# A change to a kernel

A Trainium2 kernel in Tile. Each change is traced through the code before it is run; then its result is given, and at the end why.

## The inputs

From the reference program:

~~~python
D_MODEL = 1024
BATCH = 1
SEQ = 256
DEPTH = 2
N_HEADS = 8
N_KV_HEADS = 2
HEAD_DIM = 64
ATTN_WIDTH = N_HEADS * HEAD_DIM
KV_WIDTH = N_KV_HEADS * HEAD_DIM
WINDOW = 128
ROT_DIM = HEAD_DIM // 4
ROPE_THETA = 500000.0
HGRN_HEADS = 4
HGRN_HEAD_DIM = 128
HGRN_WIDTH = HGRN_HEADS * HGRN_HEAD_DIM
CHUNK = 64
NORM_EPS = 1e-6
MASK_VALUE = -1e30
SPLITS = (ATTN_WIDTH, KV_WIDTH, KV_WIDTH, ATTN_WIDTH,
          HGRN_WIDTH, HGRN_WIDTH, HGRN_WIDTH, HGRN_WIDTH,
          D_MODEL, D_MODEL)
IN_WIDTH = 2 * ATTN_WIDTH + 2 * KV_WIDTH + 4 * HGRN_WIDTH + 2 * D_MODEL
DEPTH_2 = 1
N_ATT_HEADS = 8
ATT_WIDTH = N_ATT_HEADS * HEAD_DIM
Q_BLOCK = 128
CONV_WIDTH = 512
CONV_K = 3
N_GROUPS = 4
EXPERTS_PER_GROUP = 4
N_EXPERTS = N_GROUPS * EXPERTS_PER_GROUP
TOP_K_IN_GROUP = 2
D_EXPERT = 256
PLE_DIM = 256
EPS = 1e-6
NEG_INF = -1e30
PROJ_SIZES = (ATT_WIDTH, ATT_WIDTH, ATT_WIDTH, N_ATT_HEADS,
              CONV_WIDTH, CONV_WIDTH, CONV_WIDTH, D_MODEL, D_MODEL)
def setup_inputs(seed=0):
    out = dict(first_inputs(seed))
    for name, value in second_inputs(seed + 1).items():
        if name != "x":
            out[name + "_2"] = value
    return out
def setup_inputs(seed=0):
    import zlib
    import numpy as np
    out = dict(_drawn_inputs(seed))
    spreads = {}
    factors = {'attn_sinks': 8.0,
     'lb_logits': 6.515,
     'q_norm_g_2': 3.968,
     'k_norm_g_2': 4.785,
     'b_rg_2': 3.176,
     'b_re_2': 21.435,
     'ple_norm_g_2': 6.364}
    for name, (base, spread) in spreads.items():
        noise = np.random.default_rng([zlib.crc32(name.encode()), seed]).standard_normal(out[name].shape)
        drawn = base * np.exp(spread * noise) if base else spread * noise
        out[name] = __import__('jax').numpy.asarray(drawn.astype(out[name].dtype))
    for name, factor in factors.items():
        out[name] = (out[name] * factor).astype(out[name].dtype)
    return out
~~~

## The kernel

This version passes the check below. Parts that the changes do not touch are left out, as marked.

~~~python
from contextlib import ExitStack, contextmanager
from collections import deque
import numpy as np
import concourse.bass as bass
import concourse.tile as tile
from concourse import mybir
F32 = mybir.dt.float32
F32R = mybir.dt.float32r
I32 = mybir.dt.int32
AF = mybir.ActivationFunctionType
OP = mybir.AluOpType
AX = mybir.AxisListType
PSUM = bass.MemoryType.PSUM
SEQ = 256
DM = 1024
KT = DM // 128
EPS = 1e-6
NEG = -1e30
LEVELS = (1, 2, 4, 8, 16, 32)
NL = len(LEVELS)
NG, EG = 4, 4
NE = NG * EG
NP = NE // 2
CAP = 64
ENGINES = (mybir.EngineType.PE, mybir.EngineType.DVE, mybir.EngineType.Activation, mybir.EngineType.Pool, mybir.EngineType.SP)
# ... lines 26 to 28 left out
    cols, at = [], {}
    def put(name, arr):
        arr = np.asarray(arr, np.float32).reshape(128, -1)
        at[name] = (sum(c.shape[1] for c in cols), arr.shape[1])
        cols.append(arr)
# ... lines 34 to 49 left out
    def __init__(self):
        self.parts, self.units, self.off = [], [], 0
    def add(self, tag, arr):
        arr = np.ascontiguousarray(arr).reshape(128, -1)
        self.units.append((tag, self.off, arr.shape[1]))
        self.parts.append(arr.reshape(-1))
        self.off += arr.size
    def rows(self, tag, m):
        k, n = m.shape
        per = min(2048 // n, k // 128)
        m = m.reshape(k // (128 * per), per, 128, n).transpose(0, 2, 1, 3)
        for u in m:
            self.add(tag, u)
    def cols(self, tag, m):
        k, n = m.shape
        w = 1024 // (k // 128)
        m = m.reshape(k // 128, 128, n // (2 * w), 2, w).transpose(2, 1, 3, 0, 4)
        for u in m:
            self.add(tag, u)
def lay_out(w_in, w_up_attn, w_up_hgrn, w_out, w_in_2, w_out_att_2, w_out_conv_2, w_o_2,
# ... lines 70 to 100 left out
    ws.rows("ple", w_ple_2[0])
    for q in range(NP + 1):
        if q < NP:
            gu = [np.concatenate([w_gate_2[0, e], w_up_2[0, e]], 1) for e in (2 * q, 2 * q + 1)]
            for j in range(2):
# ... lines 106 to 116 left out
def ahead(g, n):
    tc = g.tc
    tc.cur_priority -= n
    g.off += n
    yield
    g.off -= n
    tc.cur_priority += n
def build(tc, h, units, at, n_keep, out):
    nc = tc.nc
    es = ExitStack()
    with es:
        g = Ctx()
        g.nc, g.tc, g.h, g.at = nc, tc, h, at
        g.off = 0
        g.wp = es.enter_context(tc.tile_pool(name="weights", bufs=1))
        g.keep = es.enter_context(tc.tile_pool(name="keep", bufs=1))
        g.acc = es.enter_context(tc.tile_pool(name="acc", bufs=4, space=PSUM))
        g.sm = es.enter_context(tc.tile_pool(name="sm", bufs=4, space=PSUM))
        g.units = units
        g.mid = es.enter_context(tc.tile_pool(name="mid", bufs=1))
        g.nt4 = 27
        start(g, n_keep)
        with tc.tile_pool(name="first", bufs=1) as pool:
            g.p = pool
            last = second_mix(g, *first_block(g))
        with tc.tile_pool(name="moe", bufs=1, reuse_waits="tile") as pool:
            g.p = pool
            ple_out(g, out, moe(g, last))
def bcast(ap, n=128):
    return bass.AP(tensor=ap.tensor, offset=ap.offset, ap=[[0, n]] + [list(x) for x in ap.ap])
class Stream:
    RAW = 3
    def __init__(self, g):
        self.g = g
        self.loaded = self.split = self.taken = 0
        self.raw, self.half = {}, {}
        self.n = 2 * len(g.units)
        self.done = set()
        self.low = 0
        self.bufs, self.slack = 9, 0
        self.behind = ()
        self.limit = self.n
        tags = [u[0] for u in g.units]
        self.plain0, self.plain1 = tags.index("gu"), tags.index("pg")
        self.used, self.limit = self.plain0, 2 * self.plain0
        self.pieces, self.kinds = {}, {}
        self.room, self.spare = deque(), {"raw": 0, "t4": 0}
    def give(self, *kinds):
        g = self.g
        self.room.extend(kinds)
        while self.room and self.loaded < self.plain1:
            i, kind = self.loaded, self.room.popleft()
            tag, off, w = g.units[i]
            src = g.h["w_all"][off:off + 128 * w].rearrange("(p c) -> p c", p=128)
            h = w // 2
            if kind == "t4":
                self.pieces[i] = [t4(g, "wx", F32, (128, 1040))[:, :h] for _ in range(2)]
                for c, t in enumerate(self.pieces[i]):
                    g.nc.sync.dma_start(out=t, in_=src[:, c * h:(c + 1) * h])
            else:
                if kind == "t8":
                    t = t8(g, "wx8", F32, (128, 2048))
                else:
                    t = g.wp.tile([128, 2080], F32, tag="raw", name="raw", bufs=3)
                g.nc.sync.dma_start(out=t[:, :w], in_=src)
                self.pieces[i] = t[:, :h], t[:, h:w]
            self.kinds[i] = kind
            self.loaded += 1
    def plain(self, tag, n):
        i = self.used
        assert self.g.units[i][0] == tag
        self.used += 1
        return [x.rearrange("p (k c) -> p k c", c=n) for x in self.pieces.pop(i)]
    def refill(self):
        done = [i for i in sorted(self.kinds) if i < self.used]
        self.give(*(k for k in map(self.kinds.pop, done) if k != "t8"))
        if self.loaded >= self.plain1:
            if self.split < 2 * self.plain1:
                self.split = self.low = self.taken = 2 * self.plain1
                self.limit, self.bufs = self.n, 8
            while self.room:
                self.spare[self.room.popleft()] += 1
            self.RAW = min(3, self.spare["raw"])
            self.load(self.plain1 + self.RAW)
            if self.behind:
                self.prepare(2 * self.plain1 + min(self.spare["t4"], 2 * self.spare["raw"]))
    def after(self, *ins):
        self.behind = [i.ins for i in ins]
    def load(self, upto):
        g = self.g
        while self.loaded < min(upto, len(g.units) if self.used > self.plain0 else self.plain0):
            tag, off, w = g.units[self.loaded]
            t = g.wp.tile([128, 2080], F32, tag="raw", name="raw", bufs=3)
            src = g.h["w_all"][off:off + 128 * w].rearrange("(p c) -> p c", p=128)
            if self.loaded:
                g.nc.sync.dma_start(out=t[:, :w], in_=src)
            else:
                for c in range(2):
                    s = slice(c * w // 2, (c + 1) * w // 2)
                    g.nc.sync.dma_start(out=t[:, s], in_=src[:, s])
            self.raw[self.loaded] = t
            self.loaded += 1
    def prepare(self, upto):
        g = self.g
        while self.split < min(upto, self.limit, self.low + self.bufs):
            i = self.split
            u, s = divmod(i, 2)
            self.load(u + self.RAW)
            w = g.units[u][2] // 2
            raw = self.raw[u][:, s * w:(s + 1) * w]
            hi = t4(g, "whi", F32R, (128, 1040))
            lo = t4(g, "wlo", F32R, (128, 1040))
            with ahead(g, -10), ExitStack() as es:
                for ins in self.behind:
                    es.enter_context(g.tc.issue_after(ins))
                a = g.nc.scalar.copy(hi[:, :w], raw)
                b = g.nc.vector.tensor_sub(lo[:, :w], raw, hi[:, :w].bitcast(F32))
            self.last = a, b
            self.half[i] = (hi, lo, w)
            if s:
                del self.raw[u]
            self.split += 1
    def pump(self):
        if self.split < self.low + self.bufs - self.slack:
            self.prepare(self.split + 1)
    def take(self, tag, n):
        i = self.taken
        assert self.g.units[i // 2][0] == tag, (tag, self.g.units[i // 2])
        self.taken += 1
        self.prepare(i + 1)
        hi, lo, w = self.half[i]
        v = lambda t: t[:, :w].rearrange("p (k c) -> p k c", c=n)
        return i, v(hi), v(lo)
    def free(self, i):
        self.done.add(i)
        del self.half[i]
        while self.low in self.done:
            self.low += 1
WAIT = object()
class Lazy:
    def __init__(self, make):
        self.make, self.tile = make, None
    def __call__(self):
        if self.tile is None:
            self.tile = self.make()
        return self.tile
class Act:
    def __init__(self, hi, lo, have=()):
        self.hi, self.lo, self.have = hi, lo, set(have)
class Filler:
    def __init__(self, g):
        self.g = g
        self.q = deque()
    def add(self, gen):
        self.q.append(gen)
        return gen
    def fill(self, n):
        with ahead(self.g, -self.g.off):
            return self.fill_now(n)
    def fill_now(self, n):
        done = 0
        while done < n and self.q:
            try:
                if next(self.q[0]) is WAIT:
                    break
                done += 1
                self.g.st.pump()
            except StopIteration:
                self.q.popleft()
        return done
    def until(self, gen):
        while gen in self.q:
            before = len(self.q)
            assert self.fill(1) or len(self.q) < before
    def all(self):
        self.fill(1 << 30)
        assert not self.q
def mm3(g, out, wl, wr, first, last):
    nc = g.nc
    (ah, al), (bh, bl) = wl, wr
    nc.tensor.matmul(out, ah, bh, start=first, stop=False)
    nc.tensor.matmul(out, ah, bl, start=False, stop=False)
    nc.tensor.matmul(out, al, bh, start=False, stop=last)
def rows_job(g, specs, act, n, nk=KT, per=None, tile_first=False):
    hT, lT = act.hi, act.lo
    per = per or max(1, min(1024 // n, nk // 2))
    nh = nk // per
    def part(t, ps, j, hi, lo):
        s = slice(t * 128, (t + 1) * 128)
        for k in range(per):
            kk = j * per + k
            mm3(g, ps[:, :n], (hT[:, kk, s], lT[:, kk, s]), (hi[:, k], lo[:, k]), kk == 0, kk == nk - 1)
    if tile_first:
        held = {}
        for t in range(2):
            for tag, evac in specs:
                ps = g.acc.tile([128, 512], F32, tag="acc", name="acc")
                for j in range(nh):
                    while t not in act.have:
                        yield WAIT
                    if t == 0:
# ... lines 318 to 326 left out
    else:
        for tag, evac in specs:
            while len(act.have) < 2:
                yield WAIT
            ps = [g.acc.tile([128, 512], F32, tag="acc", name="acc") for _ in range(2)]
# ... lines 332 to 345 left out
def cols_job(g, tag, act, ncol, evac, nk=KT):
    nc = g.nc
    w = 1024 // nk
    while len(act.have) < 2:
        yield WAIT
    hT, lT = act.hi, act.lo
    for c in range(ncol // 128):
        if c % 2 == 0:
            ps = g.acc.tile([128, 2, 256], F32, tag="acc", name="acc")
# ... lines 355 to 357 left out
        for k in range(nk):
            s = slice(o, o + 128)
            mm3(g, ps[:, c % 2], (hi[:, k, s], lo[:, k, s]), (hT[:, k], lT[:, k]),
                k == 0, k == nk - 1)
            if k == 3 and nk == 8:
                yield
        if (c + 1) * 128 % w == 0:
# ... lines 365 to 369 left out
def start(g, n_keep):
    nc, h = g.nc, g.h
    g.st = Stream(g)
    g.fl = Filler(g)
    g.x = [g.keep.tile([128, DM], F32, name=f"x{t}") for t in range(2)]
    g.const = g.keep.tile([128, n_keep], F32, name="const")
# ... lines 376 to 378 left out
    def c(name, n=0):
        o, k = g.at[name]
        return g.const[:, o:o + (n or k)]
    g.c = c
    g.half = g.keep.tile([128, 8], F32, name="half")
# ... lines 384 to 387 left out
def warm_up(g, n):
    ps = g.sm.tile([128, 512], F32, tag="s", name="warm")
    for i in range(n):
        g.nc.tensor.matmul(ps[:, 0:256], g.zero[:, 0:128], g.zero, start=True, stop=True)
def rsqrt_mean(g, out, ss, n, scale=1.0, eps=EPS):
    nc = g.nc
    nc.vector.tensor_scalar(out, ss, scale / n, eps * scale, op0=OP.mult, op1=OP.add)
    nc.gpsimd.tensor_tensor(out, out, g.half[:, :out.shape[-1]], op=OP.pow)
class MeanRoot:
    def __init__(self, g, x, scr, scale=1.0):
        self.g, self.x, self.scr, self.scale = g, x, scr, scale
        self.ss = g.p.tile([128, 2], F32, tag="ss", name="ss", bufs=2)
    def half(self, c):
        s = slice(c * 512, (c + 1) * 512)
        self.g.nc.scalar.activation(self.scr[:, s], self.x[:, s], AF.Square, accum_out=self.ss[:, c:c + 1])
    def end(self):
        g, ss = self.g, self.ss
        r = g.p.tile([128, 1], F32, tag="rs", name="rs", bufs=2)
        g.nc.vector.tensor_add(r, ss[:, 0:1], ss[:, 1:2])
        rsqrt_mean(g, r, r, DM, self.scale)
        return r
def norm_scale(g, x, wb, h, r, behind=None):
    nc = g.nc
    with g.tc.issue_after(behind.ins) if behind is not None else ExitStack():
        for c in range(2):
            s = slice(c * 512, (c + 1) * 512)
            nc.vector.scalar_tensor_tensor(h[:, s], x[:, s], r, wb[:, s], op0=OP.mult, op1=OP.mult)
def double_norm(g, x, wf, wb):
# ... lines 416 to 418 left out
    ss = g.p.tile([128, 2], F32, tag="ss2", name="ss2")
# ... lines 420 to 425 left out
    q = g.p.tile([128, 1], F32, tag="rs2", name="rs2")
# ... lines 427 to 436 left out
def split_to(g, hi, lo, src):
    return g.nc.scalar.copy(hi, src), g.nc.vector.tensor_sub(lo, src, hi.bitcast(F32))
def transpose_split(g, src, dst, t, b0, nb):
    nc = g.nc
    s = slice(t * 128, (t + 1) * 128)
    for b in range(b0, nb, 4):
        ps = g.sm.tile([128, 4, 128], F32, tag="s", name="tr")
        for k in range(4):
            nc.tensor.transpose(ps[:, k], src[:, (b + k) * 128:(b + k + 1) * 128], g.c("ident"))
        last = split_to(g, dst.hi[:, b:b + 4, s], dst.lo[:, b:b + 4, s], ps)
    if nb == dst.hi.shape[1]:
        dst.have.add(t)
    return last
def normed(g, wb, hT, before):
# ... lines 451 to 453 left out
    def squares(t):
        h[t] = t4(g, "h", shape=(128, DM))
        mr[t] = MeanRoot(g, g.x[t], h[t])
        for c in range(2):
            mr[t].half(c)
    def rest(t, fill, behind=None):
        norm_scale(g, g.x[t], wb, h[t], mr[t].end(), behind)
        for b in (0, 4):
            if fill:
                fl.fill((4 if b else 6) if t else 3)
            last = transpose_split(g, h[t], hT, t, b, b + 4)
        return last
# ... lines 466 to 480 left out
def load_row(g, tag, src, n=DM):
    t = g.p.tile([128, n], F32, tag=tag, name=tag, bufs=g.nwb if tag == "wb" else 1)
    g.nc.sync.dma_start(out=t, in_=bcast(src))
    return t
def first_setup(g):
    nc, h, p = g.nc, g.h, g.p
    n = g.at["ident"][1]
    nc.sync.dma_start(out=g.const[:, n:], in_=h["const"][:, n:g.const.shape[1]])
    o1 = g.at["masks"][0]
    e1 = o1 + g.at["masks"][1]
    g.masks = p.tile([128, NL, 128], F32, name="masks")
    nc.sync.dma_start(out=g.masks, in_=h["const"][:, o1:e1].rearrange("p (l t) -> p l t", t=128))
    g.hw = [load_row(g, f"hw{l}", h["hgrn_norm_w"][l], 128) for l in range(2)]
    g.sinks = [load_row(g, f"sinks{l}", h["attn_sinks"][l], 8) for l in range(2)]
def rope_tables(g):
    nc, h, k = g.nc, g.h, g.p
    pos = k.tile([128, 2], I32, name="pos")
    nc.sync.dma_start(out=pos, in_=h["positions"][0].rearrange("(t p) -> p t", p=128))
    freq = k.tile([128, 8], F32, name="freq")
# ... lines 500 to 502 left out
    posf = k.tile([128, 2], F32, name="posf")
    nc.vector.tensor_copy(posf, pos)
    ang = k.tile([128, 2, 2, 8], F32, name="ang")
    n = k.tile([128, 2, 8], F32, name="turns")
# ... lines 507 to 512 left out
    for c in (6.28125, 0.0019350051879882812, None):
        c = float(np.float32(rest)) if c is None else c
        nc.vector.scalar_tensor_tensor(si, n, -c, si, op0=OP.mult, op1=OP.add)
        rest -= c
    pi = float(np.nextafter(np.float32(np.pi), np.float32(0)))
    nc.vector.tensor_scalar(si, si, pi, -pi, op0=OP.min, op1=OP.max)
    nc.vector.scalar_tensor_tensor(co, si, -1.0, si, op0=OP.mult, op1=OP.max)
    nc.vector.tensor_scalar(co, co, -1.0, float(np.float32(np.pi / 2)), op0=OP.mult, op1=OP.add)
    nc.scalar.activation(ang, ang, AF.Sin)
    g.cos = [co[:, t] for t in range(2)]
    g.sin = [si[:, t] for t in range(2)]
def t2(g, name, dt=F32, shape=(128, 512)):
    return g.p.tile(list(shape), dt, tag="t2", name=name, bufs=g.nt2)
def t4(g, name, dt=F32, shape=(128, 4, 256)):
    return g.mid.tile(list(shape), dt, tag="t4", name=name, bufs=g.nt4)
class Pair:
    def __init__(self, g, name, dt=F32):
        self.lazy = Lazy(lambda: t4(g, name, dt, (128, 2, 512)))
    def __getitem__(self, t):
        return self.lazy()[:, t]
def t8(g, name, dt=F32, shape=(128, 8, 256)):
    return g.mid.tile(list(shape), dt, tag="t8", name=name, bufs=4)
def silu2(g, out, x, scr):
    g.nc.scalar.activation(scr, x, AF.Tanh, scale=0.5)
    g.nc.vector.scalar_tensor_tensor(out, scr, 1.0, x, op0=OP.add, op1=OP.mult)
def first_block(g):
    nc, h, p, fl = g.nc, g.h, g.p, g.fl
    g.nt2, g.nwb = 4, 2
    wb = load_row(g, "wb", h["norm_w"][0])
    nc.sync.dma_start(out=g.x[1], in_=h["x"][0, 128:256, :])
    last = None
    for l in range(2):
        last = first_layer(g, l, wb, last)
        wb = load_row(g, "wb", h["norm_w"][1] if l == 0 else h["final_norm_w"])
    return last, wb
def lower_bound(g):
    nc, h, p = g.nc, g.h, g.p
    e = t2(g, "lbe", shape=(128, 4, 128))[0:4, 0:2]
    m = g.lbr = p.tile([4, 128], F32, name="lbr")
# ... lines 552 to 561 left out
def spread_bound(g):
    nc = g.nc
    both = Pair(g, "lb")
    ps = g.sm.tile([128, 4, 128], F32, tag="s", name="lbp")
    for a in range(4):
        nc.tensor.matmul(ps[:, a], g.c("ident")[0:4, a:a + 1].to_broadcast([4, 128]), g.lbr, start=True, stop=True)
    ps = ps.rearrange("p a d -> p (a d)")
    nc.scalar.copy(both[0], ps)
    nc.vector.tensor_scalar(both[1], ps, -1.0, 1.0, op0=OP.mult, op1=OP.add)
    return both[0], both[1]
def first_layer(g, l, wb, last):
    nc, h, p, fl = g.nc, g.h, g.p, g.fl
    hT = Act(t8(g, "hTh", F32R), t8(g, "hTl", F32R))
    if l:
        lb, oml = spread_bound(g)
    sg, kin, v, gs = (Pair(g, n) for n in ("sg", "kin", "v", "gs"))
    qh = Lazy(lambda: t4(g, "qhT"))
    def evac_f(t, ps):
        nc.scalar.activation(sg[t], ps, AF.Sigmoid)
        nc.scalar.activation(kin[t], ps, AF.Sigmoid, scale=-1.0)
        if l:
            nc.vector.tensor_mul(sg[t], sg[t], oml)
            nc.vector.tensor_add(sg[t], sg[t], lb)
            nc.vector.tensor_mul(kin[t], kin[t], oml)
    def evac_qh(c, ps):
        s = qh()[:, 2 * c:2 * c + 2]
        silu2(g, s, ps, s)
    def evac_i(t, ps):
        nc.scalar.copy(v[t], ps)
    qk, va = {}, {}
    def evac_q(t, ps):
        qk[t] = p.tile([128, 10, 64], F32, tag="qk", name="qk", bufs=2)
        o = qk[t][:, 0:8, :].rearrange("p (j g) d -> p g j d", g=2)
        nc.scalar.activation(o, ps.rearrange("p (g j d) -> p g j d", g=2, d=64), AF.Copy, scale=0.125)
    def evac_kv(t, ps):
        va[t] = p.tile([128, 128], F32, tag="va", name="va", bufs=2)
        nc.scalar.copy(qk[t][:, 8:10, :], ps[:, 0:128].rearrange("p (g d) -> p g d", g=2))
        nc.scalar.copy(va[t], ps[:, 128:256])
    def evac_g(t, ps):
        silu2(g, gs[t], ps, gs[t])
        nc.vector.scalar_tensor_tensor(
            gs[t].rearrange("p (a d) -> p a d", d=128), gs[t].rearrange("p (a d) -> p a d", d=128), 0.5,
            g.hw[l].unsqueeze(1).to_broadcast([128, 4, 128]), op0=OP.mult, op1=OP.mult)
    zT = Lazy(lambda: t4(g, "zT"))
    def evac_z(c, ps):
        s = zT()[:, 2 * c:2 * c + 2]
        silu2(g, s, ps, s)
    gate = {w: [Pair(g, "gate") for _ in range(2)] for w in "ab"}
    def evac_gate(which):
        def f(c, ps):
            s = gate[which][c // 2][c % 2].rearrange("p (c t) -> p c t", c=2)
            nc.scalar.activation(s, ps, AF.Tanh, scale=0.5)
        return f
# ... lines 615 to 635 left out
    g.st.bufs, g.st.slack = 6, 1
# ... lines 637 to 642 left out
    g.st.bufs, g.st.slack = 8, 0
# ... lines 644 to 646 left out
def gate_of(gate, which, c):
    return gate[which][c // 2][c % 2].rearrange("p (c t) -> p c t", c=2)
def evac_b(g, gate):
    def f(c, ps):
        s = gate_of(gate, "b", c)
        g.nc.vector.scalar_tensor_tensor(s, s, 1.0, ps, op0=OP.add, op1=OP.mult)
    return f
def merge(g, aT, gate):
    nc, fl = g.nc, g.fl
    g.mT = Act(t8(g, "mTh", F32R), t8(g, "mTl", F32R))
    def evac_a(c, ps):
        s, m = gate_of(gate, "a", c), gate_of(gate, "b", c)
        nc.vector.scalar_tensor_tensor(s, s, 1.0, ps, op0=OP.add, op1=OP.mult)
        nc.vector.tensor_add(m, m, s)
        hi, lo = (x[:, 2 * c:2 * c + 2] for x in (g.mT.hi, g.mT.lo))
        nc.scalar.activation(hi, m, AF.Copy, scale=0.5)
        nc.vector.scalar_tensor_tensor(lo, m, 0.5, hi.bitcast(F32), op0=OP.mult, op1=OP.subtract)
    fl.add(cols_job(g, "upa", aT, 1024, evac_a, nk=4))
    fl.all()
def out_job(g, tag, order, held):
    nc = g.nc
    hT, lT = g.mT.hi, g.mT.lo
    for c, ts in order:
        ps = {t: g.acc.tile([128, 512], F32, tag="acc", name="acc") for t in ts}
# ... lines 671 to 686 left out
def project_out(g, tag, mixed=False):
    held = {}
    g.st.bufs, g.st.slack = 9, 0
    g.fl.all()
    if mixed:
        first, last = [(0, (0, 1)), (1, (0,))], [(1, (1,))]
    else:
        first, last = [(0, (0,)), (1, (0,))], [(0, (1,)), (1, (1,))]
    g.fl.add(out_job(g, tag, first, held))
    g.fl.all()
    return g.fl.add(out_job(g, tag, last, held))
def hgrn(g, l, f, kin, qh, v, gs, bT, jg):
    nc, p, fl = g.nc, g.p, g.fl
    FK, QA = t8(g, "FK"), t8(g, "QA")
    F, K, Q = FK[:, 0:4], FK[:, 4:8], QA[:, 0:4]
    A = QA[:, 4:8].rearrange("p j (t k) -> p (j t) k", t=2)
    for src, dst, name in ((f, F, "fTp"), (kin, K, "kTp")):
        for t in range(2):
            ps = g.sm.tile([128, 4, 128], F32, tag="s", name=name)
# ... lines 706 to 710 left out
    for t in range(2):
        ts = slice(t * 128, (t + 1) * 128)
        ps = g.sm.tile([128, 4, 128], F32, tag="s", name="sc")
# ... lines 714 to 718 left out
    T = F
    t_all, at = t2(g, "T"), 0
    T2 = t2(g, "T2", shape=(128, 4, 128))
    for i, w in enumerate(LEVELS):
        ps = g.sm.tile([128, 8, 64], F32, tag="s", name="sc")
# ... lines 724 to 734 left out
        if w == 1:
            new = T2
        else:
            new = t_all[:, at:at + 4 * n].rearrange("p (a n) -> p a n", a=4)
            at += 4 * n
        nc.vector.tensor_mul(new, tv[:, :, :, 0], tv[:, :, :, 1])
        T = new
        m = cut(halves(g.masks[:, i].unsqueeze(1), w)[:, :, :, 1]).bitcast(I32)
        out = cut(halves(A, w)[:, :, :, 1])
        data = ps if w == 1 else ps.rearrange("p a (n b) -> p a n b", b=w)
        nc.vector.copy_predicated(out, m.to_broadcast(list(out.shape)), data)
        fl.fill(2)
    ps = g.sm.tile([128, 8, 64], F32, tag="s", name="sc")
# ... lines 748 to 754 left out
    ps = g.sm.tile([128, 4, 128], F32, tag="s", name="kdp")
# ... lines 756 to 761 left out
    ps = g.sm.tile([128, 4, 128], F32, tag="s", name="U")
    for a in range(4):
        nc.tensor.matmul(ps[:, a], kd[:, a], vt[0][:, a], start=True, stop=True)
    S = t2(g, "S", shape=(128, 4, 128))
    nc.scalar.copy(S, ps)
    pso = []
    for t in range(2):
        ps = g.sm.tile([128, 4, 128], F32, tag="s", name="o")
# ... lines 770 to 777 left out
    for t in range(2):
        o = t2(g, "o", shape=(128, 4, 128))
        nc.scalar.activation(o, pso[t], AF.Square)
        r = p.tile([128, 4], F32, tag="or", name="or", bufs=2)
# ... lines 782 to 788 left out
def attention(g, l, qk, va, zT, jz):
    nc, p, fl = g.nc, g.p, g.fl
    qT = t4(g, "qT")
    kT = p.tile([128, 256], F32, tag="kTa", name="kTa")
    psk = g.sm.tile([128, 256], F32, tag="s", name="kTp")
    for t in range(2):
# ... lines 795 to 804 left out
        ps = g.sm.tile([128, 4, 128], F32, tag="s", name="qTp")
# ... lines 806 to 812 left out
    for t in range(2):
        nk = t + 1
        ts = slice(t * 128, (t + 1) * 128)
        def dots(ps, j, gg):
            gs = slice(gg * 64, (gg + 1) * 64)
            nc.tensor.matmul(ps, qT[gs, j, ts], kT[gs, :nk * 128], start=True, stop=True)
        def add_mask(out, ps, nh, hs):
            mask = g.c("neg_band") if t else g.c("neg_band")[:, 128:256]
            nc.vector.tensor_add(out, ps, mask.unsqueeze(1).to_broadcast([128, nh, nk * 128]))
        PT = probabilities(g, ((2, 3, 3), (1, 0, 1))[t], nk, dots, add_mask, sink)
        ps = g.sm.tile([128, 4, 128], F32, tag="s", name="aTp")
# ... lines 824 to 833 left out
def probabilities(g, steps, nk, dots, add_mask, sink=None):
    nc, p, fl = g.nc, g.p, g.fl
    n = nk * 128
    P = t8(g, "P", shape=(128, 8, n)) if nk > 1 else t4(g, "P", shape=(128, 8, n))
    m = p.tile([128, 3, 8], F32, tag="m", name="m", bufs=2)
    nh = 4 // nk
    for j0 in range(0, 4, nh):
        ps = [g.sm.tile([128, nh, n], F32, tag="s", name="S") for _ in range(2)]
# ... lines 842 to 844 left out
        for half in range(2):
            hs = slice(4 * half + j0, 4 * half + j0 + nh)
            add_mask(P[:, hs], ps[half], nh, hs)
            nc.vector.tensor_reduce(m[:, 0, hs], P[:, hs], op=OP.max, axis=AX.X)
    if sink is not None:
        nc.vector.tensor_max(m[:, 0], m[:, 0], sink)
        nc.vector.tensor_sub(m[:, 1], sink, m[:, 0])
    nc.vector.tensor_scalar(m[:, 0], m[:, 0], -1.0, None, op0=OP.mult)
    if sink is not None:
        nc.scalar.activation(m[:, 1], m[:, 1], AF.Exp)
    fl.fill(steps[0])
    for j in range(8):
        nc.scalar.activation(P[:, j], P[:, j], AF.Exp, bias=m[:, 0, j:j + 1], accum_out=m[:, 2, j:j + 1])
    PT = []
    for half in range(2):
        hs = slice(4 * half, 4 * half + 4)
        if sink is not None:
            nc.vector.tensor_add(m[:, 2, hs], m[:, 1, hs], m[:, 2, hs])
        nc.vector.reciprocal(m[:, 1, hs], m[:, 2, hs])
# ... lines 864 to 867 left out
        for b in range(nk):
            ps = g.sm.tile([128, 4, 128], F32, tag="s", name="PTp")
# ... lines 870 to 874 left out
def second_mix(g, last, wf):
    nc, h, p, fl = g.nc, g.h, g.p, g.fl
    wb = load_row(g, "wb", h["attn_norm_g_2"][0])
    bf = load_row(g, "bf", h["b_f_2"][0], 8)
    gq = p.tile([128, 2], F32, name="gq")
# ... lines 880 to 882 left out
    cw = p.tile([128, 12], F32, name="cw")
    nc.sync.dma_start(out=cw, in_=h["conv_w"])
    nc.vector.tensor_mul(gq[:, 0:1], gq[:, 0:1], gq[:, 1:2])
    hT = Act(t8(g, "hTh", F32R), t8(g, "hTl", F32R))
    qn, kn, v = Pair(g, "qn"), Pair(g, "kn"), Pair(g, "v2")
    lf = p.tile([128, 2, 8], F32, name="lf")
    tmp8 = p.tile([128, 2, 2, 8], F32, name="tmp8")
    def evac_norm(store, scale):
        def f(t, ps):
            pv = ps.rearrange("p (h d) -> p h d", d=64)
            s = store[t].rearrange("p (h d) -> p h d", d=64)
            r = p.tile([128, 8], F32, tag="r8", name="r8", bufs=2)
            nc.scalar.activation(s, pv, AF.Square)
            nc.vector.tensor_reduce(r, s, op=OP.add, axis=AX.X)
            rsqrt_mean(g, r, r, 64, scale)
            nc.vector.tensor_mul(s, pv, r.unsqueeze(2).to_broadcast([128, 8, 64]))
        return f
    def evac_v(c):
        def f(t, ps):
            if c == 0:
                nc.scalar.copy(v[t][:, 0:260], ps[:, 0:260])
                return
            nc.scalar.copy(v[t][:, 260:512], ps[:, 0:252])
            a, b = tmp8[:, t, 0], tmp8[:, t, 1]
            nc.vector.tensor_add(a, ps[:, 252:260], bf)
            nc.vector.scalar_tensor_tensor(b, a, -1.0, a, op0=OP.mult, op1=OP.max)
            nc.scalar.activation(b, b, AF.Exp, scale=-1.0)
            nc.vector.tensor_scalar(b, b, 1.0, None, op0=OP.add)
            nc.scalar.activation(b, b, AF.Ln)
            nc.vector.scalar_tensor_tensor(lf[:, t], a, 0.0, b, op0=OP.min, op1=OP.subtract)
# ... lines 913 to 915 left out
    def evac_cc(c, ps):
        nc.scalar.copy(cc_()[:, 2 * c:2 * c + 2], ps)
    def evac_cu(c, ps):
        cc, y = cc_(), y_()
        if c == 0:
            u_.append(t4(g, "u", shape=(128, 4, 258)))
            nc.vector.memset(u_[0][:, :, 0:2], 0.0)
        u = u_[0]
        nc.vector.tensor_mul(u[:, 2 * c:2 * c + 2, 2:258], cc[:, 2 * c:2 * c + 2], ps)
        for k in range(2 * c, 2 * c + 2):
            nc.vector.tensor_scalar(y[:, k], u[:, k, 0:256], cw[:, k:k + 1], None, op0=OP.mult)
            for j in (1, 2):
                nc.vector.scalar_tensor_tensor(y[:, k], u[:, k, j:j + 256], cw[:, 4 * j + k:4 * j + k + 1],
                                               y[:, k], op0=OP.mult, op1=OP.add)
    def evac_cb(c, ps):
        s, y = slice(2 * c, 2 * c + 2), y_()
        if c == 0:
            cT.hi, cT.lo = t4(g, "cTh", F32R), t4(g, "cTl", F32R)
        nc.vector.tensor_mul(y[:, s], y[:, s], ps)
        split_to(g, cT.hi[:, s], cT.lo[:, s], y[:, s])
    gate = {w: [Pair(g, "gate") for _ in range(2)] for w in "ab"}
    def evac_gate(which):
        def f(c, ps):
            s = gate[which][c // 2][c % 2].rearrange("p (c t) -> p c t", c=2)
            nc.scalar.activation(s, ps, AF.Tanh, scale=0.5)
        return f
# ... lines 942 to 949 left out
    for t in range(2):
# ... lines 951 to 953 left out
        for b in (0, 4):
            fl.fill(5 if t and not b else 4)
            transpose_split(g, hh, hT, t, b, b + 4)
    fl.until(jv)
    g.st.bufs, g.st.slack = 6, 1
    qT, kT = t4(g, "qT2"), t4(g, "kT2")
    L = [t4(g, "L", shape=(128, 2, 4, 128)) for _ in range(2)]
# ... lines 961 to 966 left out
    for t in range(2):
        ts = slice(t * 128, (t + 1) * 128)
        for src, dst in ((qn[t], qT), (kn[t], kT)):
            ps = g.sm.tile([128, 4, 128], F32, tag="s", name="qT2p")
            for j in range(4):
                nc.tensor.transpose(ps[:, j], src[:, j * 128:(j + 1) * 128], g.c("ident"))
            if dst is qT:
                nc.scalar.activation(dst[:, :, ts], ps, AF.Copy, scale=gq[:, 0:1])
            else:
                nc.scalar.copy(dst[:, :, ts], ps)
        fl.fill(1)
    yT = Act(t4(g, "yTh", F32R), t4(g, "yTl", F32R), (0, 1))
    B = t8(g, "B", shape=(128, 2, 8, 128))
    X = [t4(g, "X", shape=(128, 8, 128)), B[:, 1]]
    band = g.c("neg_band")[:, 128:256].unsqueeze(1).to_broadcast([128, 4, 128])
    for t in range(2):
        for half in range(2):
            hs = slice(4 * half, 4 * half + 4)
            ps = g.sm.tile([128, 4, 128], F32, tag="s", name="cum")
# ... lines 986 to 989 left out
    for t in range(2):
        nk = t + 1
        ts = slice(t * 128, (t + 1) * 128)
        def dots(ps, j, hg):
            hs = slice(hg * 64, hg * 64 + 64)
            nc.tensor.matmul(ps, qT[hs, j, ts], kT[hs, j, :nk * 128], start=True, stop=True)
        def add_mask(out, ps, nh, hs):
            if t:
                bias = B[:, :, hs].rearrange("p b h s -> p h b s")
                out, ps = (x.rearrange("p h (b s) -> p h b s", b=2) for x in (out, ps))
            else:
                bias = X[0][:, hs]
            nc.vector.tensor_add(out, ps, bias)
        PT = probabilities(g, ((4, 3, 3), (4, 3, 1))[t], nk, dots, add_mask)
        ps = g.sm.tile([128, 4, 128], F32, tag="s", name="yTp")
        for j in range(4):
            for b in range(nk):
                for hg in range(2):
                    a = 2 * j + hg
                    nc.tensor.matmul(ps[hg * 64:hg * 64 + 64, j], v[b][:, a * 64:(a + 1) * 64], PT[hg][:, b, j],
                                     start=(j == 0 and b == 0), stop=(j == 3 and b == nk - 1), skip_group_check=True)
        split_to(g, yT.hi[:, :, ts], yT.lo[:, :, ts], ps)
    g.st.bufs, g.st.slack = 8, 0
# ... lines 1013 to 1015 left out
def moe(g, last):
    nc, h, p, fl, tc = g.nc, g.h, g.p, g.fl, g.tc
    g.nwb = 1
    wb = load_row(g, "wb", h["ffn_norm_g_2"][0])
    wr = p.tile([128, KT, 20], F32, name="wr")
    nc.sync.dma_start(out=wr, in_=h["w_route"].rearrange("p (k c) -> p k c", c=20))
    br = p.tile([128, 20], F32, name="br")
    nc.sync.dma_start(out=br[:, 0:4], in_=bcast(h["b_rg_2"][0]))
    nc.sync.dma_start(out=br[:, 4:20], in_=bcast(h["b_re_2"][0]))
    pt = p.tile([128, 2, 256], F32, tag="sig", name="pt", bufs=3)
    nc.sync.dma_start(out=pt, in_=h["p_2"][0, 0].rearrange("(t p) d -> p t d", p=128))
    pT = [p.tile([128, 2, 256], F32R, tag="sig", name=n, bufs=3) for n in ("pTh", "pTl")]
    ps = g.sm.tile([128, 2, 256], F32, tag="s", name="pTp")
# ... lines 1029 to 1033 left out
    def ple_job():
        held = [g.st.take("ple", 1024) for _ in range(2)]
        for t in range(2):
            ple.append(t4(g, f"ple{t}", shape=(128, DM)))
            s = slice(t * 128, (t + 1) * 128)
            for c in range(2):
                cs = slice(c * 512, (c + 1) * 512)
                ps = g.acc.tile([128, 512], F32, tag="acc", name="acc")
                for k, (_, hi, lo) in enumerate(held):
                    mm3(g, ps, (pT[0][:, k, s], pT[1][:, k, s]), (hi[:, 0, cs], lo[:, 0, cs]), k == 0, k == 1)
                nc.scalar.activation(ple[t][:, cs], ps, AF.Copy, scale=0.5)
                yield
        for i, _, _ in held:
            g.st.free(i)
    def small(name, shape, dt=F32):
        return p.tile([128] + list(shape), dt, name=name)
    g.st.bufs, g.st.slack = 10, 0
    prio = g.c("prio")
    hh, hl, xw, rs, D = [], [], [], [], []
    h2T = t8(g, "h2T")
    psr = g.sm.tile([128, 2, 20], F32, tag="s", name="psr")
    psp = g.sm.tile([128, 3, NE], F32, tag="s", name="psp")
# ... lines 1056 to 1064 left out
    def route(t, b):
        c = slice(b * 512, (b + 1) * 512)
        ts = slice(t * 128, (t + 1) * 128)
        nc.vector.tensor_mul(xw[t][:, c], g.x[t][:, c], wb[:, c])
        ps = g.sm.tile([128, 4, 128], F32, tag="s", name="tr")
        for k in range(4):
            nc.tensor.transpose(ps[:, k], xw[t][:, (4 * b + k) * 128:(4 * b + k + 1) * 128], g.c("ident"))
        ins = nc.scalar.copy(h2T[:, 4 * b:4 * b + 4, ts], ps)
        for k in range(4 * b, 4 * b + 4):
            nc.tensor.matmul(psr[:, t], h2T[:, k, ts], wr[:, k], start=False, stop=(k == KT - 1), skip_group_check=True)
        return ins
    def choose(t):
# ... lines 1077 to 1081 left out
        beat, tie = small(f"beat{t}", (4, 4, 4)), small(f"tie{t}", (4, 4, 4))
        nc.vector.tensor_reduce(m, lt, op=OP.max, axis=AX.X)
        nc.vector.tensor_tensor(tie, lj, li, op=OP.is_equal)
        nc.vector.tensor_scalar(gd[:, t], lt, m, None, op0=OP.subtract)
        nc.vector.tensor_tensor(beat, lj, li, op=OP.is_gt)
        nc.vector.scalar_tensor_tensor(kt, gd[:, t], 0.0, prio, op0=OP.is_equal, op1=OP.mult)
        nc.vector.tensor_mul(tie.rearrange("p g i j -> p g (i j)"), tie.rearrange("p g i j -> p g (i j)"),
                             g.c("before").unsqueeze(1).to_broadcast([128, 4, 16]))
        nc.vector.tensor_reduce(m, kt, op=OP.max, axis=AX.X)
        nc.vector.tensor_add(beat, beat, tie)
        nc.vector.tensor_scalar(oh[:, t], kt, m, None, op0=OP.is_equal)
# ... lines 1093 to 1095 left out
        if t == 0:
            nc.tensor.matmul(psp[:, 0], g.c("ustrict"), flat(sel[:, 0]), start=True, stop=True)
            nc.tensor.matmul(psp[:, 1], g.c("ones"), flat(sel[:, 0]), start=True, stop=False)
        else:
            nc.tensor.matmul(psp[:, 1], g.c("ustrict"), flat(sel[:, 1]), start=False, stop=True)
        nc.vector.scalar_tensor_tensor(place[:, t], psp[:, t], 1.0, flat(sel[:, t]), op0=OP.add, op1=OP.mult)
# ... lines 1102 to 1106 left out
    def parts(t, a, b):
        with tc.issue_after(a.ins), tc.issue_after(b.ins):
            nc.scalar.activation(hh[t], xw[t], AF.Copy, scale=rs[t])
            nc.vector.scalar_tensor_tensor(hl[t], xw[t], rs[t], hh[t].bitcast(F32), op0=OP.mult, op1=OP.subtract)
    def combine(t):
# ... lines 1112 to 1114 left out
        nc.scalar.activation(ge, gd[:, t], AF.Exp, accum_out=gsum[:, t:t + 1])
        nc.vector.tensor_reduce(m4, le, op=OP.max, axis=AX.X)
        nc.vector.tensor_sub(d, le, ex(m4))
        nc.scalar.activation(d, d, AF.Exp)
# ... lines 1119 to 1126 left out
    def begin(t, b):
        if b == 0:
            mr.append(MeanRoot(g, g.x[t], hh[t]))
        mr[t].half(b)
        return route(t, b)
    def end(t, moved):
        rs.append(mr[t].end())
        placed = choose(t)
        parts(t, moved, placed)
        combine(t)
    with ahead(g, -20):
        begin(0, 0)
        begin(1, 0)
        moved = begin(0, 1)
        fl.fill(2)
        end(0, moved)
        fl.until(last)
        fl.add(ple_job())
        g.st.prepare(g.st.limit)
        g.st.give("t8", "t4", "t4", "raw", "t4", "t4", "raw", "t4", "t4")
        end(1, begin(1, 1))
    fl.all()
    g.st.give("t8", "t4", "t4", "raw", "t4")
    cnt = small("cnt", (1,))
    cnti = small("cnti", (1,), I32)
    hs = [[t8(g, f"hs{i}", F32, (128, 4, 512)) for _ in range(2)] for i in range(2)]
    slots = [d.rearrange("p e s -> p (e s)") for d in D]
    held = {}
    def gather(i, k, t, j):
        ks = slice(k * 128, (k + 1) * 128)
        if t == 0 and j == 0:
            held[k] = g.acc.tile([128, 512], F32, tag="acc", name="acc")
        nc.tensor.matmul(held[k], (hh, hl)[j][t][:, ks], slots[t][:, i * 512:(i + 1) * 512],
                         start=(t == 0 and j == 0), stop=(t == 1 and j == 1))
        if t and j:
            copy = nc.vector.tensor_copy if k % 2 else nc.scalar.copy
            copy(hs[i][k // 4][:, k % 4], held[k])
    for t, j in ((0, 0), (0, 1), (1, 0), (1, 1)):
        for k in range(4):
            gather(0, k, t, j)
    for k in range(4, KT):
        for t, j in ((0, 0), (0, 1), (1, 0), (1, 1)):
            gather(0, k, t, j)
    cs = small("cs", (NP,))
    DT = small("DT", (NP, 256), F32R)
    def to_slots():
        for t in range(2):
            nc.tensor.matmul(psp[:, 2], g.c("ones"), flat(sel[:, t]), start=(t == 0), stop=(t == 1))
        nc.vector.tensor_reduce(cnt, psp[:, 2], op=OP.max, axis=AX.X)
        nc.vector.tensor_copy(cnti, cnt)
        psc = g.sm.tile([128, NP, 2], F32, tag="s", name="psc")
        for q in range(NP):
            for t in range(2):
                nc.tensor.matmul(psc[:, q], slots[t][:, q * 128:(q + 1) * 128].bitcast(F32),
                                 flat(comb[:, t])[:, 2 * q:2 * q + 2], start=(t == 0), stop=(t == 1))
        for i in range(2):
            r = slice(64 * i, 64 * i + 64)
            nc.vector.tensor_copy(cs[r], psc[r, :, i])
        for t in range(2):
            for b in range(2):
                ps = g.sm.tile([128, 4, 128], F32, tag="s", name="DTp")
# ... lines 1188 to 1191 left out
    acc, hid, y = [], {}, {}
    def gate_up(q, j):
        if j == 0:
            hid[q] = g.sm.tile([128, 512], F32, tag="s", name="au")
        w = [g.st.plain("gu", 512) for _ in range(2)]
        for k in range(4):
            kk = 4 * j + k
            for i in range(2):
                half, o = divmod(2 * q + i, 8)
                nc.tensor.matmul(hid[q][64 * i:64 * i + 64], hs[half][kk // 4][:, kk % 4, o * 64:(o + 1) * 64],
                                 w[i][k // 2][:, k % 2], start=(kk == 0), stop=(kk == KT - 1), skip_group_check=True)
        g.st.refill()
    def product(q):
        ps = hid[q]
        a = p.tile([128, 256], F32, tag="hid", name="hid", bufs=2)
        nc.scalar.activation(a, ps[:, 0:256], AF.Silu)
        nc.vector.scalar_tensor_tensor(a, a, cs[:, q:q + 1], ps[:, 256:512], op0=OP.mult, op1=OP.mult)
        hid[q] = a
    def turn(q):
        ps = g.sm.tile([128, 2, 128], F32, tag="s", name="hTp")
        for k in range(2):
            nc.tensor.transpose(ps[:, k], hid[q][:, k * 128:(k + 1) * 128], g.c("ident"))
        hid[q] = p.tile([128, 2, 128], F32, tag="hidT", name="hidT", bufs=2)
        nc.scalar.copy(hid[q], ps)
    def down(q):
        hT = hid.pop(q)
        w = [g.st.plain("down", 1024) for _ in range(2)]
        y[q] = t4(g, "yh", F32R, (128, DM)), t4(g, "yl", F32R, (128, DM))
        for c in range(2):
            c2 = slice(c * 512, (c + 1) * 512)
            ps = g.sm.tile([128, 512], F32, tag="s", name="y")
            for k in range(2):
                for i in range(2):
                    nc.tensor.matmul(ps[64 * i:64 * i + 64], hT[:, k, 64 * i:64 * i + 64], w[i][k][:, 0, c2],
                                     start=(k == 0), stop=(k == 1), skip_group_check=True)
            last = split_to(g, y[q][0][:, c2], y[q][1][:, c2], ps)
        if q > NP - 3:
            g.st.after(*last)
        g.st.refill()
    def scatter(q, t):
        if not acc:
            acc.extend([g.acc.tile([128, 512], F32, tag="acc", name="acc") for _ in range(2)] for _ in range(2))
        ts = slice(t * 128, (t + 1) * 128)
        for c in range(2):
            c2 = slice(c * 512, (c + 1) * 512)
            for i in range(2):
                nc.tensor.matmul(acc[t][c], DT[:, q, ts], y[q][i][:, c2],
                                 start=(q == 0 and i == 0), stop=(q == NP - 1 and i == 1))
    def finish(t, c):
        if c == 0:
            scatter(NP - 1, t)
        c2 = slice(c * 512, (c + 1) * 512)
        nc.vector.tensor_add(g.x[t][:, c2], g.x[t][:, c2], acc[t][c])
    tc.mark_branch_hint_location("past", "LikelyTaken", engines=list(ENGINES))
    to_slots()
    gate_up(0, 0)
    for k in range(KT):
        for t, j in ((0, 0), (0, 1), (1, 0), (1, 1)):
            gather(1, k, t, j)
    gate_up(0, 1)
    product(0)
    overflow(g, cnti, wb, rs, place, comb)
    g.st.give("t4", "t4")
    g.wb = load_row(g, "wb", h["ple_norm_g_2"][0])
    for q in range(NP):
        if q + 1 < NP:
            gate_up(q + 1, 0)
        turn(q)
        if q + 1 < NP:
            gate_up(q + 1, 1)
            product(q + 1)
        if q:
            for t in range(2):
                scatter(q - 1, t)
        down(q)
    return finish
def overflow(g, cnti, wb, rs, place, comb):
    nc, h, p, tc = g.nc, g.h, g.p, g.tc
    first = [i for i, u in enumerate(g.units) if u[0] == "gu"]
    second = [i for i, u in enumerate(g.units) if u[0] == "down"]
    n = nc.values_load(cnti[0:1, 0:1], min_val=0, max_val=SEQ)
    with tc.If(n > CAP, label="past"):
        hT = [t4(g, "ohT") for _ in range(2)]
        cw = []
        for t in range(2):
# ... lines 1277 to 1279 left out
            for b in range(2):
                ps = g.sm.tile([128, 4, 128], F32, tag="s", name="otr")
# ... lines 1282 to 1284 left out
            w = p.tile([128, NE], F32, tag="ocw", name="ocw", bufs=2)
# ... lines 1286 to 1289 left out
        def weights(u, s):
            _, off, w = g.units[u]
            raw = p.tile([128, 512], F32, tag="sig", name="oraw", bufs=3)
            src = h["w_all"][off:off + 128 * w].rearrange("(p c) -> p c", p=128)
            nc.sync.dma_start(out=raw, in_=src[:, s * 512:(s + 1) * 512])
            return raw
        for e in range(NE):
            q, i = divmod(e, 2)
            au = [g.sm.tile([128, 512], F32, tag="s", name="oau") for _ in range(2)]
# ... lines 1299 to 1303 left out
            both = p.tile([128, 2, 256], F32, tag="sig", name="oa", bufs=3)
            for t in range(2):
# ... lines 1306 to 1308 left out
                ps = g.sm.tile([128, 2, 128], F32, tag="s", name="oaTp")
                for k in range(2):
                    nc.tensor.transpose(ps[:, k], a[:, k * 128:(k + 1) * 128], g.c("ident"))
                aT.append(p.tile([128, 2, 128], F32, tag="hidT", name="oaT", bufs=2))
                nc.scalar.copy(aT[t], ps)
            for c in range(2):
                c2 = slice(c * 512, (c + 1) * 512)
                ps = [g.sm.tile([128, 512], F32, tag="s", name="oy") for _ in range(2)]
# ... lines 1317 to 1322 left out
def ple_out(g, out, finish):
    nc, h, p = g.nc, g.h, g.p
    hT = t8(g, "h3h", F32R), t8(g, "h3l", F32R)
    rs, held = [], {}
    for t in range(2):
        ts = slice(t * 128, (t + 1) * 128)
        xw = t4(g, "xw3", shape=(128, DM))
        with ahead(g, 100):
            for b in range(2):
# ... lines 1332 to 1334 left out
                ps = g.sm.tile([128, 4, 128], F32, tag="s", name="tr")
# ... lines 1336 to 1342 left out
        for c in range(2):
            n = 256 if t and c else 512
            ps = [g.acc.tile([128, 512], F32, tag="acc", name="acc") for _ in range(512 // n)]
            for j in range(4):
                if t == 0:
                    held[c, j] = g.st.take("pg", 512)
            for q in range(512 // n):
# ... lines 1350 to 1356 left out
                s = p.tile([128, 512], F32, tag="sig", name="sig", bufs=3)
# ... lines 1358 to 1362 left out
_WEIGHTS = ["w_in", "w_up_attn", "w_up_hgrn", "w_out", "w_in_2", "w_out_att_2", "w_out_conv_2", "w_o_2",
            "w_gate_2", "w_up_2", "w_down_2", "w_pg_2", "w_ple_2"]
_SMALL = ["x", "positions", "norm_w", "attn_sinks", "hgrn_norm_w", "lb_logits", "final_norm_w", "p_2",
          "attn_norm_g_2", "b_f_2", "q_norm_g_2", "k_norm_g_2", "ffn_norm_g_2", "b_rg_2", "b_re_2", "ple_norm_g_2"]
def host_arrays(inputs):
    inputs = {k: np.asarray(v) for k, v in inputs.items()}
    ws = lay_out(**{n: inputs[n] for n in _WEIGHTS})
    const, at, n_keep = constants()
    arrays = {n: np.ascontiguousarray(inputs[n]) for n in _SMALL}
    arrays["w_all"] = np.concatenate(ws.parts)
    arrays["const"] = const
    arrays["conv_w"] = np.ascontiguousarray(
        inputs["conv_w_2"][0].reshape(3, 4, 128).transpose(2, 0, 1).reshape(128, 12))
    route = np.concatenate([inputs["w_rg_2"][0], inputs["w_re_2"][0]], 1)
    arrays["w_route"] = np.ascontiguousarray(route.reshape(KT, 128, 20).transpose(1, 0, 2).reshape(128, KT * 20))
    return arrays, ws.units, at, n_keep
def kernel(**inputs):
    import concourse.bacc as bacc
    from concourse.bass_utils import run_bass_kernel_spmd
    arrays, units, at, n_keep = host_arrays(inputs)
    nc = bacc.Bacc("TRN2", target_bir_lowering=False, num_devices=1)
    h = {n: nc.dram_tensor(f"in_{n}_dram", a.shape, mybir.dt.from_np(a.dtype), kind="ExternalInput").ap()
         for n, a in arrays.items()}
    out = nc.dram_tensor("out_0_dram", (1, SEQ, DM), F32, kind="ExternalOutput").ap()
    with tile.TileContext(nc) as tc:
        build(tc, h, units, at, n_keep, out)
    r = run_bass_kernel_spmd(nc, [{f"in_{n}_dram": a for n, a in arrays.items()}], core_ids=[0])
    return r.results[0]["out_0_dram"]
~~~

## The check

Each version is built for the chip and then run in the instruction-level simulator with its race detector on. The run must end, and the outputs must be finite and agree with the reference within bounds. A version can fail by a data race, a semaphore race, a deadlock, NaN or inf, wrong values, a read of memory that it has not written, or a refusal by the build. The simulator fills memory that was never written with NaN and refuses most reads of bytes that still belong to an earlier tile. Tile gives a tile its slot at its first write; tiles of one tag take their slots in the order in which the code first writes them, while other ready work may be reordered; a deadlock over slots is found when the kernel is built.

## Change 1, to the kernel above

~~~diff
--- before.py
+++ after.py
@@ -160,12 +160,15 @@
         self.plain0, self.plain1 = tags.index("gu"), tags.index("pg")
         self.used, self.limit = self.plain0, 2 * self.plain0
         self.pieces, self.kinds = {}, {}
+        self.early = deque((self.plain0, self.plain0 + 1))
+        self.order = deque(range(self.plain0 + 2, self.plain1))
         self.room, self.spare = deque(), {"raw": 0, "t4": 0}
     def give(self, *kinds):
         g = self.g
         self.room.extend(kinds)
-        while self.room and self.loaded < self.plain1:
-            i, kind = self.loaded, self.room.popleft()
+        while self.room and (self.order or self.early):
+            kind = self.room.popleft()
+            i = (self.early if kind == "t8" else self.order).popleft()
             tag, off, w = g.units[i]
             src = g.h["w_all"][off:off + 128 * w].rearrange("(p c) -> p c", p=128)
             h = w // 2
@@ -181,7 +184,8 @@
                 g.nc.sync.dma_start(out=t[:, :w], in_=src)
                 self.pieces[i] = t[:, :h], t[:, h:w]
             self.kinds[i] = kind
-            self.loaded += 1
+        if not self.order:
+            self.loaded = max(self.loaded, self.plain1)
     def plain(self, tag, n):
         i = self.used
         assert self.g.units[i][0] == tag
@@ -1143,7 +1147,7 @@
         fl.until(last)
         fl.add(ple_job())
         g.st.prepare(g.st.limit)
-        g.st.give("t8", "t4", "t4", "raw", "t4", "t4", "raw", "t4", "t4")
+        g.st.give("t4", "t4", "raw", "t4", "t4", "raw", "t4", "t4", "t8")
         end(1, begin(1, 1))
     fl.all()
     g.st.give("t8", "t4", "t4", "raw", "t4")
@@ -1225,21 +1229,22 @@
                     nc.tensor.matmul(ps[64 * i:64 * i + 64], hT[:, k, 64 * i:64 * i + 64], w[i][k][:, 0, c2],
                                      start=(k == 0), stop=(k == 1), skip_group_check=True)
             last = split_to(g, y[q][0][:, c2], y[q][1][:, c2], ps)
-        if q > NP - 3:
+        if q > NP - 4:
             g.st.after(*last)
         g.st.refill()
-    def scatter(q, t):
+    def scatter(q, t, cs=(0, 1)):
         if not acc:
             acc.extend([g.acc.tile([128, 512], F32, tag="acc", name="acc") for _ in range(2)] for _ in range(2))
         ts = slice(t * 128, (t + 1) * 128)
-        for c in range(2):
+        for c in cs:
             c2 = slice(c * 512, (c + 1) * 512)
             for i in range(2):
                 nc.tensor.matmul(acc[t][c], DT[:, q, ts], y[q][i][:, c2],
                                  start=(q == 0 and i == 0), stop=(q == NP - 1 and i == 1))
     def finish(t, c):
-        if c == 0:
-            scatter(NP - 1, t)
+        if t:
+            scatter(NP - 2, t, (c,))
+        scatter(NP - 1, t, (c,))
         c2 = slice(c * 512, (c + 1) * 512)
         nc.vector.tensor_add(g.x[t][:, c2], g.x[t][:, c2], acc[t][c])
     tc.mark_branch_hint_location("past", "LikelyTaken", engines=list(ENGINES))
@@ -1261,7 +1266,7 @@
             gate_up(q + 1, 1)
             product(q + 1)
         if q:
-            for t in range(2):
+            for t in range(2 if q < NP - 1 else 1):
                 scatter(q - 1, t)
         down(q)
     return finish
~~~

### Trace

**1. The hunks, in order.**
- `Stream.__init__`: adds `early` (first two plain units) and `order` (the other plain units).
- `give`: the unit index comes from `early` for kind `"t8"`, else from `order`. `loaded` no longer counts up; it jumps to `plain1` when `order` is empty. Tags `t4`, `t8`, `raw`.
- First `give` in `moe`: the same kinds, with `"t8"` moved last.
- `down`: `g.st.after` from `q > NP - 4`, so q = 5, 6, 7.
- `scatter`: a column argument `cs`. `finish`: scatters per column, plus `scatter(NP - 2, t, (c,))` for t = 1. PSUM `acc`.
- Main loop: at q = 7 only t = 0 of `scatter(6, t)` runs.

**2. Unit mapping.** Write the plain units as p0 to p47: eight pairs, each with four `gu` and two `down`. The asserts in `plain` fix the order of use as gu(0) p0–p3, gu(1) p4–p7, down(0) p8–p9.
First give: t4 p2, t4 p3, raw p4, t4 p5, t4 p6, raw p7, t4 p8, t4 p9, t8 p0. Second: t8 p1, t4 p10, t4 p11, raw p12, t4 p13.
Could a unit be popped before it is loaded? `gate_up(0, 0)` pops p0 and p1, and both are given by then. `self.pieces[i]` is keyed by unit, and `plain` pops `self.used`, so the out-of-order loads reach the right reader. In the t8 and raw cases the halves are `t[:, :h], t[:, h:w]`; in the t4 case they are two tiles. The weight values stay right.

**3. Can `early` run dry?** `"t8"` occurs once in each of the first two explicit gives and not in `give("t4", "t4")`, and `refill` filters with `if k != "t8"`. Two pops meet two entries. At the loop's end `early` is empty and `order` alone ends it; left-over room goes to `spare` in `refill`.

**4. `loaded` as a stale counter.** Between the gives it stays at plain0. Its readers are `load`, `refill` and the `max` in `give`. `load` is reached only through `prepare`, bounded by `self.limit` = 2·plain0, which `g.st.prepare(g.st.limit)` has already worked toward, or through `refill` once `loaded >= plain1`. Within the first stretch `load` is also capped at plain0, since `used` equals plain0. After `order` empties, `max(self.loaded, self.plain1)` gives plain1, so the next load is the first `pg` unit. No unit is loaded twice.

**5. Refill by hand.** Before any plain use, 14 units are loaded.
- `gate_up(0,0)`: p0 and p1 are t8, so nothing is given; loaded 14, used 2.
- `gate_up(0,1)`: p2, p3 are t4, so p14, p15; loaded 16.
- `give("t4", "t4")`: 18.
- `gate_up(1,0)`: raw, t4: 20. `gate_up(1,1)`: t4, raw: 22. `down(0)`: t4, t4: 24, used 10.

The old code also stood at 24 there: its p9 was t8 and gave nothing. From there 14 stay in flight (11 t4, 3 raw), so the list empties at used = 34, after `down(4)`. Room and spare are empty, RAW is 0, and `load(plain1)` does nothing.

**6. The t8 slots.** There are four. First writes run h2T, p0, p1, the two `hs[0]` tiles, then the two `hs[1]` tiles. When p0 is written, the pair `mTh`, `mTl` and h2T leave one slot. p1 follows `fl.until(last)`, which releases the mT pair. `hs[0]` then takes two slots, with h2T dead after routing. `hs[1]` needs two more: both come from p0 and p1, whose readers are all in `gate_up(0, 0)`, ahead of `gather(1, ...)`. Formerly one came from p9, released only in `down(0)`. No cycle arises here; the wait has become shorter.

**7. p0 behind the t4 loads on the SP queue.** Could a load ahead of it wait on p0's reader? The t4 tiles of the first give have the same sequence among t4 first writes as before, and their slots come from work written earlier than any `gate_up`. The raw tiles likewise follow the stream's earlier splits. None needs p0, so the queue drains.

**8. Earlier `after`.** From `down(5)` on, `behind` is set and `prepare(2 * self.plain1 + min(spare t4, 2 * spare raw))` may run. Each half takes two t4 tiles, which is what one spare t4 unit returned. `load(u + self.RAW)` runs ahead by RAW units only after lower units have had both halves split, so live raws stay within the spare ones. With RAW = 0 the bound is `2 * plain1`, and nothing is split without a raw tile. `issue_after` orders the splits behind instructions already written, so it points backward.

**9. t4 slots with y[6] kept longer.** There are 27 tiles. In the middle, say at `down(6)`: 11 t4 units (pieces or halves made from spares) are 22 tiles, `ple` 2, new y[6] 2: 26. y[5] has had both scatters, since q = 6 is below `NP - 1`.
At `down(7)`, y[6] cannot be released. Counting naively gives 22 + 2 + 2 + 2 = 28, above 27. Are all 22 really taken? After `down(6)` 46 units are used, so only p46 and p47 remain, at most 4 tiles. Halves are bounded by `2 * spare["raw"]`, at most 6, hence 12 tiles. Sum: 4 + 12 + 2 + 2 + 2 = 22. The naive count was wrong, and the slots suffice.

**10. t4 in `ple_out`.** `held[c, j]` covers eight halves, 16 tiles. With `ple` 2, y[6] and y[7] 4, and two `xw3`, that is 24. So no first write before `finish(1, c)` has to wait for y[6]'s release, which closes the circular wait on the printed allocations. Part of `ple_out` is left out.

**11. The accumulation order.** For acc[0][c], PE program order gives q = 0…5 and 6 in the loop, then 7 in `finish(0, c)`. For acc[1][c]: q = 0…5 in the loop, then 6 and 7 in `finish(1, c)`. `start` is only at q = 0, i = 0 and `stop` only at q = 7, i = 1. Each tile is a full 2 KiB bank, so the start of one does not clear another; the Trainium skill's PSUM page limits such a clear to the bank and the quadrants written. DT and y are not popped, so the late operands still exist.
`finish(t, c)` now scatters its own column before its `tensor_add`, and the add reads only that bank. The calls are in left-out lines; one call per column was already needed for the add to cover x.

**12. acc slots.** Four tiles in `acc`; the t = 0 gate projection in `ple_out` needs two, one per column, and acc[0][0] and acc[0][1] are released by t = 0's adds. acc[1] keeps its slots through t = 0 as before. No new PSUM tile is made, and the new matmuls have the same f32r operands as the old.

**13. Weighing.** No step leaves a fault standing. The riskiest new access is the read of y[6] in `finish(1, c)`, long after y[7] and the pg halves have taken slots; `min(self.spare["t4"], 2 * self.spare["raw"])` and the eight halves of `held` keep t4 under 27. The forecast is a run that ends with right values, with residual doubt over left-out `ple_out` lines.

Verdict before the run: it passes the check (chance of passing: 88 in 100).

### Result

The version passed the check. It also gave the right result on a Trainium2 chip.

## Why change 1 passed

A near version deadlocked:

~~~text
DeadlockException: Deadlock detected!
Tile wb_7547 (needed by I-7548, InstDMACopy from kernel.py::483) is waiting for a slot of tag 'wb' (without tag= or offset=, a tile's tag is its name) of pool 'moe' (bufs=1); all of that tag's slots are held by wb_5857.
Tile hs1_6134 (needed by I-6260, InstTensorCopy from kernel.py::1163) is waiting for a slot of tag 't8' of pool 'mid' (bufs=4); all of that tag's slots are held by hs0_6132, hs0_6133, wx8_6028, wx8_6114.
[cut]
~~~

From that version to this one:

~~~diff
--- before.py
+++ after.py
@@ -161,10 +161,13 @@
         self.used, self.limit = self.plain0, 2 * self.plain0
         self.pieces, self.kinds = {}, {}
+        self.early = deque((self.plain0, self.plain0 + 1))
+        self.order = deque(range(self.plain0 + 2, self.plain1))
         self.room, self.spare = deque(), {"raw": 0, "t4": 0}
     def give(self, *kinds):
         g = self.g
         self.room.extend(kinds)
-        while self.room and self.loaded < self.plain1:
-            i, kind = self.loaded, self.room.popleft()
+        while self.room and (self.order or self.early):
+            kind = self.room.popleft()
+            i = (self.early if kind == "t8" else self.order).popleft()
             tag, off, w = g.units[i]
             src = g.h["w_all"][off:off + 128 * w].rearrange("(p c) -> p c", p=128)
@@ -182,5 +185,6 @@
                 self.pieces[i] = t[:, :h], t[:, h:w]
             self.kinds[i] = kind
-            self.loaded += 1
+        if not self.order:
+            self.loaded = max(self.loaded, self.plain1)
     def plain(self, tag, n):
         i = self.used
@@ -1147,5 +1151,5 @@
         end(1, begin(1, 1))
     fl.all()
-    g.st.give("t8", "t4", "raw", "t4", "t4")
+    g.st.give("t8", "t4", "t4", "raw", "t4")
     cnt = small("cnt", (1,))
     cnti = small("cnti", (1,), I32)
~~~

The easiest place to break is the `t8` tag, `bufs=4`. After `h2T`, its next first writes are two streamed pieces, two `hs[0]` tiles and two `hs[1]` tiles. `hs[0]` is read up to q = 3, so both `hs[1]` tiles must take the streamed pieces' slots.

In the near version `give` took units in plain order. With `"t8"` ninth in the first call and first in the second, those pieces were p8 and p9. By the asserted order of `plain`, they are read in `down(0)`, written after `gather(1, ...)` and after `overflow`. The message prints that state: `hs1_6134` waits while `hs0_6132, hs0_6133, wx8_6028, wx8_6114` hold every slot. It also shows `wb_7547` waiting for `wb_5857`. Likely this is the `ple_norm_g_2` row behind `overflow`, which still needs the old `wb`; the cut text hides the rest of the cycle.

`i = (self.early if kind == "t8" else self.order).popleft()` binds the two pieces to p0 and p1, both read in `gate_up(0, 0)`, ahead of `gather(1, ...)` and `overflow`. The deciding rule, that with all of a tag's slots held the next tile's first write waits until a holder of one of them is released, comes from the code's `bufs=4` and the message.

The trace in hindsight. Step 6 is loose on the `mT` pair: `fl.until(last)` stands ahead of the first `give` too, so p0 follows it in the code just as p1 does; no conclusion rests on that. Step 6 decided it: the next six tiles after `h2T`, four slots, and "whose readers are all in `gate_up(0, 0)`". The recounts hold: 24 units loaded at 10 used, the list empty at 34, and 22 and 24 `t4` tiles in steps 9 and 10. Step 13 ranks the late read of `y[6]` as riskiest; the near run points to the `t8` slots instead. Step 6 also says that formerly one slot came from p9, released in `down(0)`; that count is right, yet that kernel passes, and the printed lines do not show how its last `hs[1]` tile was scheduled. Steps 10 and 12 rested on left-out `ple_out` lines. The pass settles that the longer hold on `y[6]`, with the `acc[1]` slots held to the same adds as before, deadlocks nothing in this build.

To carry over. When streamed loads change order but share a slot tag with later tiles, work out which unit each slot kind now carries, and check whether its last reader comes after the tile that needs the slot, where the wait can close a cycle, especially across a conditional block.
